# A change to a kernel

A Trainium2 kernel in Tile for eight cores. Each change is traced through the code before it is run; then its result is given, and at the end why.

## The inputs

From the reference program:

~~~python
D_MODEL = 1024
BATCH = 1
SEQ = 2048
DEPTH = 1
N_META = 16
RWKV_HEADS = 8
RWKV_HEAD_DIM = 64
RWKV_DIM = RWKV_HEADS * RWKV_HEAD_DIM
DECAY_LORA = 64
AAA_LORA = 64
GATE_LORA = 128
RWKV_GN_EPS = RWKV_HEAD_DIM * 1e-5
ATTN_Q_HEADS = 8
ATTN_KV_HEADS = 2
ATTN_HEAD_DIM = 64
ATTN_GROUP = ATTN_Q_HEADS // ATTN_KV_HEADS
ATTN_DIM = ATTN_Q_HEADS * ATTN_HEAD_DIM
KV_DIM = ATTN_KV_HEADS * ATTN_HEAD_DIM
WINDOW = 128
BLOCK = 128
REL_BUCKETS = 32
REL_MAX_EXACT = 16
REL_MAX_DIST = 128
D_FF = 2816
CONV_WIDTH = 3
NORM_EPS = 1e-6
MASK_VALUE = -1e30
RWKV_IN = 3 * RWKV_DIM + DECAY_LORA + AAA_LORA + GATE_LORA
ATTN_IN = ATTN_DIM + 2 * KV_DIM
IN_DIM = RWKV_IN + ATTN_IN
MIX_DIM = RWKV_DIM + ATTN_DIM
kernel_name = "hymba_rwkv7_swa_convffn_layer"
_first_inputs = setup_float32
_narrow_inputs = setup_float32
~~~

## The kernel

This version passes the check below. Parts that the changes do not touch are left out, as marked.

~~~python
import math
import numpy as np
import concourse.bass as bass
from concourse import mybir
from concourse.expressions import smax, smin
from concourse.libnrt import ArmIdentity
from concourse.replica_groups import get_dma_mask_from_physical
from concourse.kernels.custom_comms.mesh import tile_mesh_allgather_device
F32 = mybir.dt.float32
BF = mybir.dt.bfloat16
ACT = mybir.ActivationFunctionType
ALU = mybir.AluOpType
AX = mybir.AxisListType
GROUP = [list(range(8))]
T = 258
C = 43
NCH = 6
CA = 86
HALO = 128
MCOL = HALO + T
NU = 402
NEG = -1e30
WB = 304
WM = 624
def input_shard_spec():
    return {}
def _bf(a):
    import ml_dtypes
    return np.ascontiguousarray(np.asarray(a, np.float32).astype(ml_dtypes.bfloat16))
def _bucket(d):
    d = np.maximum(d, 0)
    df = np.maximum(d, 16).astype(np.float32)
    large = 16 + (np.log(df / np.float32(16)) / np.float32(math.log(8.0)) * np.float32(16)).astype(np.int32)
    large = np.minimum(large, 31)
    return np.where(d < 16, d, large)
def _consts():
    i128 = np.arange(128)
    cols = {}
    parts = []
    off = 0
    def add(name, arr):
        nonlocal off
        full = np.zeros((128, arr.shape[1]), np.float32)
        full[: arr.shape[0]] = arr
        cols[name] = (off, arr.shape[0], arr.shape[1])
        off += arr.shape[1]
        parts.append(full)
    add("ident", np.eye(128))
    blk = (i128[:, None] // 64 == i128[None] // 64).astype(np.float32)
# ... lines 50 to 54 left out
    t = np.arange(C)[None]
    def st2(m):
        full = np.zeros((128, m.shape[1]))
        full[0:C] = m
        full[64:64 + C] = m
        return full
# ... lines 61 to 84 left out
def kernel(tc, ins, outs):
    nc = tc.nc
    out = outs[0]
    V, S, G, PE = nc.vector, nc.scalar, nc.gpsimd, nc.tensor
    cols, carr, _ = _consts()
    NCC = carr.shape[1]
    const_d = nc.inline_tensor(_bf(carr), name="kconst")
# ... lines 92 to 94 left out
    flag_d = nc.inline_tensor(pc, name="kflag")
# ... lines 96 to 102 left out
    rst_d = nc.inline_tensor(_bf(rs_m.reshape(128, 4 * T)), name="krst")
    scr_b = nc.dram_tensor("scr_b", [8, WB + WM], BF)
    out_mine = nc.dram_tensor("out_mine", [T, 1024], BF)
    out_all = nc.dram_tensor("out_all", [8 * T, 1024], BF)
    pid = nc.partition_id()
# ... lines 108 to 110 left out
    with es:
        sb = es.enter_context(tc.sbuf_pool(name="sb", bufs=1))
        wp = es.enter_context(tc.sbuf_pool(name="wp", bufs=1))
# ... lines 114 to 116 left out
        ch1 = ch1s.enter_context(tc.sbuf_pool(name="ch1", bufs=1, reuse_waits="tile"))
        tmp = sb = nrms.enter_context(tc.sbuf_pool(name="nrm", bufs=1, reuse_waits="tile"))
        def P(dt=F32):
            return psp.tile([128, 512 if dt == F32 else 1024], dt, name="ps", tag="ps", bufs=5)
        def PA(dt=F32):
            return psp.tile([128, 512 if dt == F32 else 1024], dt, name="pa", tag="pa", bufs=3)
        def per(shape, dt, name):
            return sb.tile(shape, dt, name=name, tag=name, bufs=1)
        def pc1(shape, dt, name):
            return ch1.tile(shape, dt, name=name, tag=name, bufs=1)
        def keep(shape, dt, name):
            return sbp.tile(shape, dt, name=name, tag=name, bufs=1)
# ... lines 129 to 131 left out
        EPS = {1024e-6: 0, 64e-6: 1, 64 * 64e-5: 2}
        def rsq(o, i, eps, op):
            if op == ALU.max:
                S.activation(o, i, ACT.Abs_reciprocal_sqrt)
            else:
                S.activation(o, i, ACT.Abs_reciprocal_sqrt, bias=epsc[0:o.shape[0], EPS[eps]:EPS[eps] + 1])
        cst = keep([128, NCC], BF, "cst")
        nc.scalar.dma_start(cst[:], const_d[:, :])
        def K(name):
            o, p, w = cols[name]
            return cst[0:p, o:o + w]
        ident = K("ident")
        flag = keep([128, 2], F32, "flag")
        nc.gpsimd.dma_start(flag[:], flag_d[bass.ds(pid, 1), :, :].rearrange("a p c -> (a p) c"))
        rst = keep([128, 4 * T], BF, "rst")
        xr = [tmp.tile([128, 1024], BF, name=f"xr{i}", tag=f"xr{i}", bufs=1) for i in range(4)]
        h0 = smax(pid * T - 144, 0)
        m0 = smax(pid * T - 16, 0)
        mt16 = tmp.tile([16, 1024], BF, name="mt16", bufs=1)
        nc.sync.dma_start(xr[1][0:16, :], x[bass.ds(m0, 16), :])
        nc.sync.dma_start(xr[1][16:128, :], x[bass.ds(pid * T, 112), :])
        nc.sync.dma_start(mt16[:], ins["meta_tokens"][:, :])
        nc.sync.dma_start(xr[2][:], x[bass.ds(pid * T + 112, 128), :])
        nc.sync.dma_start(xr[3][0:2, :], x[bass.ds(pid * T + 240, 2), :])
        nc.sync.dma_start(xr[3][2:18, :], ins["meta_tokens"][:, :])
        nc.sync.dma_start(xr[0][:], x[bass.ds(h0, 128), :])
        wi = ins["w_in"][0].rearrange("(k p) n -> p k n", p=128)
        wic = [None] * 5
        for i in (3, 1, 0, 2, 4):
            wic[i] = wp.tile([128, 8, 512], BF, name=f"wi{i}", tag="w", bufs=6)
            nc.sync.dma_start(wic[i][:], wi[:, :, 512 * i:512 * i + 512])
        def w_in(k, a, b):
            i = a // 512
            return wic[i][:, k, a - 512 * i:b - 512 * i]
        vrow = tmp.tile([60, 128], BF, name="vrow", bufs=1)
        VR = {}
        r0 = 0
        for nm, n in (("shift_mu", 14), ("decay_w0", 4), ("aaa_a0", 4), ("k_k", 4), ("k_a", 4), ("r_k", 4),
                      ("lnx_w", 4), ("lnx_b", 4), ("norm1_w", 8), ("norm2_w", 8)):
            VR[nm] = r0
            src = ins[nm][0]
            if nm == "r_k":
                src = src.flatten()
            nc.scalar.dma_start(vrow[r0:r0 + n, :], src.rearrange("(n p) -> n p", p=128))
            r0 += n
        for nm in ("q_norm_w", "k_norm_w"):
            VR[nm] = r0
            for hh in range(2):
                nc.scalar.dma_start(vrow[r0:r0 + 1, 64 * hh:64 * hh + 64], ins[nm][0:1, :])
            r0 += 1
        crow = [tmp.tile([88, 128], BF, name=f"crow{i}", bufs=1) for i in range(2)]
        for i in range(2):
            nc.scalar.dma_start(crow[0][44 * i:44 * i + 44, :], ins["conv_w"][0, i].rearrange("(n p) -> n p", p=128))
        nc.scalar.dma_start(crow[1][0:44, :], ins["conv_w"][0, 2].rearrange("(n p) -> n p", p=128))
        nc.scalar.dma_start(crow[1][44:88, :], ins["conv_b"][0].rearrange("(n p) -> n p", p=128))
        lora = keep([128, 512], BF, "lora")
        nc.scalar.dma_start(lora[0:64, :], ins["decay_up"][0])
        nc.scalar.dma_start(lora[64:128, :], ins["aaa_up"][0])
        gup = keep([128, 512], BF, "gup")
        nc.scalar.dma_start(gup[:], ins["gate_up"][0])
        nc.scalar.dma_start(rst[:], rst_d[:, :])
        relb0 = per([33, 8], BF, "relb0")
        V.memset(relb0[32:33, :], 1.0)
        nc.scalar.dma_start(relb0[0:32, :], ins["rel_bias"][:, :])
        snk0 = per([128, 8], BF, "snk0")
        nc.scalar.dma_start(snk0[:], ins["sinks"][0:1, :].partition_broadcast(128))
        relb = per([33, 8], BF, "relb")
        snk = keep([128, 8], BF, "snk")
        for o_, i_ in ((relb, relb0), (snk, snk0)):
# ... lines 201 to 203 left out
        for i in range(2):
            woc.append(wp.tile([128, 8, 512], BF, name=f"wo{i}", tag="w", bufs=6))
# ... lines 206 to 208 left out
        for i in range(11):
            wt = wp.tile([128, 8, 2, 256], BF, name=f"wu{i}", tag="w", bufs=6)
# ... lines 211 to 213 left out
        vec = keep([128, 60], F32, "vec")
        ps = P(dt=BF)
        PE.transpose(ps[:, 0:60], vrow[:], ident[0:60, 0:60])
        V.tensor_copy(vec[:], ps[:, 0:60])
        cvec = keep([128, 176], F32, "cvec")
        for i in range(2):
            ps = P(dt=BF)
            PE.transpose(ps[:, 0:88], crow[i][:], ident[0:88, 0:88])
            V.tensor_copy(cvec[:, 88 * i:88 * i + 88], ps[:, 0:88])
        def vc(nm, i=0):
            o = VR[nm] + i
            return vec[:, o:o + 1]
        def vr(nm, n):
            return vec[:, VR[nm]:VR[nm] + n]
        omu = keep([128, 14], F32, "omu")
        V.tensor_scalar(omu[:], vr("shift_mu", 14), -1.0, 1.0, ALU.mult, ALU.add)
        w0h = keep([128, 8], F32, "w0h")
        V.tensor_scalar(w0h[:], vec[:, VR["decay_w0"]:VR["decay_w0"] + 8], 0.5, None, ALU.mult)
        kas = keep([128, 8], F32, "kas")
        V.tensor_scalar(kas[:, 0:4], vr("k_a", 4), 0.5, None, ALU.mult)
        V.tensor_scalar(kas[:, 4:8], vr("k_a", 4), -0.5, 1.0, ALU.mult, ALU.add)
        n32 = keep([128, 16], F32, "n32")
        V.tensor_scalar(n32[:], vec[:, VR["norm1_w"]:VR["norm1_w"] + 16], 32.0, None, ALU.mult)
        lw8 = keep([128, 4], F32, "lw8")
        V.tensor_scalar(lw8[:], vr("lnx_w", 4), 8.0, None, ALU.mult)
        kn8 = keep([128, 1], F32, "kn8")
        V.tensor_scalar(kn8[:], vc("k_norm_w"), 8.0, None, ALU.mult)
        snkn = keep([128, 8], F32, "snkn")
        V.tensor_scalar(snkn[:], snk[:], -1.0, None, ALU.mult)
        bv = tmp.tile([8, WB + WM], BF, name="bv", bufs=1)
        o_oh = cols["onehot"][0]
        for a, b in ((0, 512), (512, WB + WM)):
            ps = P()
            PE.matmul(ps[0:8, 0:b - a], relb[:], cst[0:33, o_oh + a:o_oh + b], start=True, stop=True)
            V.tensor_copy(bv[:, a:b], ps[0:8, 0:b - a])
        nc.gpsimd.dma_start(scr_b[:, :], bv[:])
        mtz = tmp.tile([16, 1024], BF, name="mtz", bufs=1)
# ... lines 251 to 253 left out
        uT = pc1([128, 8, NU], BF, "uT")
# ... lines 255 to 258 left out
        for i in (1, 2, 3, 0):
            n = rows[i]
            ssq = tmp.tile([128, 1], F32, name="ssq", tag="ssq", bufs=4)
            scr = tmp.tile([128, 1024], BF, name="scrx", tag="scrx", bufs=2)
            S.activation(scr[0:n, :], xr[i][0:n, :], ACT.Square, accum_out=ssq[0:n, :])
            rs = tmp.tile([128, 1], F32, name="rs", tag="rs", bufs=4)
            rsq(rs[0:n, :], ssq[0:n, :], 1024e-6, ALU.add)
            xn = tmp.tile([128, 1024], BF, name=f"xn{i}", tag=f"xn{i}", bufs=1)
            V.tensor_scalar(xn[0:n, :], xr[i][0:n, :], rs[0:n, :], None, ALU.mult)
            xs.append((i, xn))
        for i, xn in xs:
            n = rows[i]
            for kh in range(2):
# ... lines 272 to 275 left out
                V.tensor_tensor(uT[:, 4 * kh:4 * kh + 4, coff[i]:coff[i] + n], pv[:, :, 0:n],
                                n32[:, 4 * kh:4 * kh + 4].unsqueeze(2).to_broadcast([128, 4, n]), ALU.mult)
        for i in (1, 2, 3):
            n = 2 if i == 3 else 128
# ... lines 280 to 286 left out
        tmp = sb = e2s.enter_context(tc.sbuf_pool(name="e2", bufs=2, reuse_waits="tile"))
        pm = per([128, 14, T], BF, "pm")
        for m in (12, 13, 4, 5, 6, 7, 0, 1, 2, 3, 8, 9, 10, 11):
            ps = P()
# ... lines 291 to 293 left out
            tm = tmp.tile([128, T], F32, name="tm", tag="tm", bufs=3)
            S.activation(tm[:], ps[:, 1:T + 1], ACT.Copy, scale=omu[:, m:m + 1])
            V.scalar_tensor_tensor(pm[:, m, :], ps[:, 0:T], vc("shift_mu", m), tm[:], ALU.mult, ALU.add)
        rT, kT, vT = pm[:, 0:4, :], pm[:, 4:8, :], pm[:, 8:12, :]
        th_w = tmp.tile([128, T], BF, name="th_w", bufs=1)
        S.activation(th_w[0:64, :], pm[0:64, 12, :], ACT.Tanh)
        V.tensor_copy(th_w[64:128, :], pm[64:128, 12, :])
        sg = tmp.tile([128, T], BF, name="sg", bufs=1)
# ... lines 302 to 305 left out
        for i in range(4):
# ... lines 307 to 310 left out
            PE.matmul(ps[:, 0:T], lora[64:128, 128 * i:128 * i + 128], th_w[64:128, :], start=True, stop=True)
            S.activation(ta[:, i, :], ps[:, 0:T], ACT.Tanh, bias=w0h[:, 4 + i:5 + i], scale=0.5)
        gT = pc1([128, 4, T], BF, "gT")
        for i in range(4):
            ps = P()
            PE.matmul(ps[:, 0:T], gup[:, 128 * i:128 * i + 128], sg[:], start=True, stop=True)
            S.copy(gT[:, i, :], ps[:, 0:T])
        qn = pc1([128, 4, T], BF, "qn")
        for i in range(4):
# ... lines 320 to 323 left out
            q2 = tmp.tile([128, NU], BF, name="q2", tag="q2", bufs=1)
            S.activation(q2[:, 0:T], ps[:, 0:T], ACT.Square)
            qs = tmp.tile([128, NU], F32, name="qs", tag="qs", bufs=1)
# ... lines 327 to 329 left out
            rq = tmp.tile([128, NU], F32, name="rq", tag="rq", bufs=1)
            rsq(rq[:, 0:T], ps2[:, 0:T], 64e-6, ALU.add)
            V.tensor_tensor(qn[:, i, :], qs[:, 0:T], rq[:, 0:T], ALU.mult)
        kn = pc1([128, 2, NU], BF, "kn")
        wkd = per([128, 8, 2, 128], BF, "wkd")
        for dd in range(2):
            G.tensor_copy(wkd[:, :, :, 64 * dd:64 * dd + 64], wic[4][:, :, 256:384].rearrange("p k (g d) -> p k g d", g=2))
        for g in range(2):
# ... lines 338 to 340 left out
            q2 = tmp.tile([128, NU], BF, name="q2", tag="q2", bufs=1)
            S.activation(q2[:], ps[:, 0:NU], ACT.Square)
            qs = tmp.tile([128, NU], F32, name="qs", tag="qs", bufs=1)
# ... lines 344 to 346 left out
            rq = tmp.tile([128, NU], F32, name="rq", tag="rq", bufs=1)
            rsq(rq[:], ps2[:, 0:NU], 64e-6, ALU.add)
            V.tensor_tensor(kn[:, g, :], qs[:], rq[:], ALU.mult)
        vtok = []
        for j in range(3):
            if j < 2:
                uv = tmp.tile([128, 8, 102], BF, name="uv", tag="uv", bufs=1)
# ... lines 354 to 357 left out
            for (src, o, n) in ((uT, 86 * j, 128), (uv, 0, 102)):
# ... lines 359 to 361 left out
                vt = ch1.tile([128, 128], BF, name=f"vtok{j}{n}", tag=f"vtok{j}{n}", bufs=1)
                S.copy(vt[0:n, :], ps[0:n, 0:128])
                vtok.append(vt)
        f4 = lambda t_: t_.rearrange("p a b -> p (a b)")
        q4 = lambda t_: t_.rearrange("p a (c s) -> p a c s", c=NCH)
        CD = math.exp(-0.5) * 0.5
        lwt = tw
        V.tensor_scalar(f4(lwt), f4(tw), -CD, -CD, ALU.mult, ALU.add)
        cs = per([128, 4 * T], F32, "cs")
        V.tensor_tensor_scan(cs[:], rst[:], f4(lwt), 0.0, ALU.mult, ALU.add)
        cs4 = cs[:].rearrange("p (a c s) -> p a c s", a=4, c=NCH)
        ep = per([128, 4, NCH, C + 1], BF, "ep")
        V.memset(ep[:, :, :, 0:1], 1.0)
        Dend = pc1([128, 4, NCH], F32, "Dend")
        S.activation(Dend[:], cs4[:, :, :, C - 1], ACT.Exp)
        Dcu = pc1([128, 4 * NCH], F32, "Dcu")
        G.tensor_copy(Dcu[:].rearrange("p (c a) -> p c a", a=4), Dend[:].rearrange("p a c -> p c a"))
        em = per([128, 4, NCH, C], BF, "em")
        S.activation(em[:].rearrange("p a c s -> p (a c s)"), cs[:], ACT.Exp, scale=-1.0)
        S.activation(ep[:].rearrange("p a c s -> p (a c) s")[:, :, 1:C + 1], cs[:].rearrange("p (x s) -> p x s", s=C), ACT.Exp)
        kkr = per([128, 4, T], BF, "kkr")
        for i in range(4):
            V.tensor_scalar(kkr[:, i, :], kT[:, i, :], vc("k_k", i), None, ALU.mult)
        sq = tmp.tile([128, 4, T], BF, name="sq", tag="sq4", bufs=2)
        V.tensor_tensor(f4(sq[:]), f4(kkr[:]), f4(kkr[:]), ALU.mult)
        rn = per([128, 4, T], F32, "rn")
        for i in range(4):
            ps = P()
            PE.matmul(ps[:, 0:T], K("blk"), sq[:, i, :], start=True, stop=True)
            rsq(rn[:, i, :], ps[:, 0:T], 1e-24, ALU.max)
        kk = kkr
        V.scalar_tensor_tensor(f4(kk[:]), f4(rn[:]), 1e12, f4(kkr[:]), ALU.min, ALU.mult)
        SP = 21
        ARf = pc1([128, 4 * NCH * 2 * C + SP], BF, "AR")
        btf = pc1([128, 4 * T + SP], BF, "bt")
        ktf = pc1([128, 4 * T + SP], BF, "kt")
        bhf = pc1([128, 4 * T + SP], BF, "bh")
        khf = pc1([128, 4 * T + SP], BF, "kh_")
        for t_ in (ARf, btf, ktf, bhf, khf):
            G.memset(t_[:, t_.shape[1] - SP:], 0.0)
        AR = ARf[:, 0:8 * T].rearrange("p (a c x s) -> p a c x s", a=4, c=NCH, x=2)
        bt, kt, bh, kh_ = (t_[:, 0:4 * T].rearrange("p (a c s) -> p a c s", a=4, c=NCH) for t_ in (btf, ktf, bhf, khf))
        V.scalar_tensor_tensor(AR[:, :, :, 0, :].rearrange("p a c s -> p (a c) s"),
                               f4(kk[:]).rearrange("p (x s) -> p x s", s=C), -1.0,
                               ep[:, :, :, 0:C].rearrange("p a c s -> p (a c) s"), ALU.mult, ALU.mult)
        V.tensor_tensor(AR[:, :, :, 1, :], q4(rT), ep[:, :, :, 1:C + 1], ALU.mult)
        sga = tmp.tile([128, 4, T], BF, name="sga", tag="sq4", bufs=2)
        V.tensor_scalar(f4(sga[:]), f4(ta[:]), 0.5, 0.5, ALU.mult, ALU.add)
        V.tensor_tensor(f4(sga[:]), f4(sga[:]), f4(kk[:]), ALU.mult)
        V.tensor_tensor(btf[:, 0:4 * T], f4(sga[:]), em[:].rearrange("p a c s -> p (a c s)"), ALU.mult)
        k2 = per([128, 4, T], BF, "k2")
        for i in range(4):
            V.tensor_scalar(k2[:, i, :], ta[:, i, :], kas[:, i:i + 1], kas[:, 4 + i:5 + i], ALU.mult, ALU.add)
        V.tensor_tensor(f4(k2[:]), f4(k2[:]), f4(kT), ALU.mult)
        V.tensor_tensor(ktf[:, 0:4 * T], f4(k2[:]), em[:].rearrange("p a c s -> p (a c s)"), ALU.mult)
        Db = Dend[:].unsqueeze(3).to_broadcast([128, 4, NCH, C])
        V.tensor_tensor(bh, bt, Db, ALU.mult)
        V.tensor_tensor(kh_, kt, Db, ALU.mult)
        brk = tmp.tile([128, 4, T], BF, name="brk", tag="sq4", bufs=2)
        for i in range(4):
            V.scalar_tensor_tensor(brk[:, i, :], rT[:, i, :], vc("r_k", i), k2[:, i, :], ALU.mult, ALU.mult)
        bvl = pc1([128, 4, T], BF, "bvl")
        for i in range(4):
            ps = P()
            PE.matmul(ps[:, 0:T], K("blk"), brk[:, i, :], start=True, stop=True)
            V.tensor_tensor(bvl[:, i, :], ps[:, 0:T], vT[:, i, :], ALU.mult)
            V.tensor_scalar(bvl[:, i, :], bvl[:, i, :], vc("lnx_b", i), None, ALU.add)
        NU4 = 4 * NCH
        hs2 = [slice(0, 64), slice(64, 128)]
        hc2 = [slice(0, C), slice(64, 64 + C)]
        RHS = pc1([128, NU4, 128], BF, "RHS")
        tokl = {}
        for nm in ("bh", "kh", "v"):
            tokl[nm] = pc1([128, NU4, 64], BF, "tok_" + nm)
        pmf = f4(pm[:])
        for g in range(3):
            for q_i, nm in enumerate(("a", "v", "bh", "kh")):
                ps = P(dt=BF)
                pv = ps[:, 0:512].rearrange("p (u d) -> p u d", u=8)
                for i in range(8):
                    c, a = 2 * g + i // 4, i % 4
                    u = a * NCH + c
                    src, o = {"a": (ARf, 2 * u * C), "bh": (bhf, u * C), "kh": (khf, u * C), "v": (pmf, (8 + a) * T + C * c)}[nm]
                    for hs in hs2:
                        PE.transpose(pv[hs, i, :], src[hs, o:o + 64], ident[hs, hs])
                dst = RHS[:, 8 * g:8 * g + 8, 0:64] if nm == "a" else tokl[nm][:, 8 * g:8 * g + 8, :]
                if q_i % 2 == 0:
                    S.copy(dst, pv)
                else:
                    V.tensor_copy(dst, pv)
        AM = pc1([128, NU4, 5 * C], BF, "AM")
        e2s.close()
        tmp = sb = ch2s.enter_context(tc.sbuf_pool(name="ch2", bufs=2, reuse_waits="tile"))
# ... lines 455 to 457 left out
        for v in range(12):
            ps = PA()
            pv = ps[:, 0:10 * C].rearrange("p (w s) -> p w s", w=2)
            for w in range(2):
                un = 2 * v + w
                c, a = un // 4, un % 4
                u = a * NCH + c
                for hs in hs2:
                    ar = ARf[hs, 2 * u * C:2 * u * C + 2 * C]
                    PE.matmul(pv[hs, w, 0:2 * C], btf[hs, u * C:u * C + 64], ar, start=True, stop=True)
                    PE.matmul(pv[hs, w, 2 * C:4 * C], ktf[hs, u * C:u * C + 64], ar, start=True, stop=True)
                    PE.matmul(pv[hs, w, 4 * C:5 * C], ARf[hs, 2 * u * C:2 * u * C + 64], btf[hs, u * C:u * C + C], start=True, stop=True)
            V.tensor_tensor(AM[:, 2 * v:2 * v + 2, :], pv, K("maskA").unsqueeze(1).to_broadcast([128, 2, 5 * C]), ALU.mult)
        for g in range(3):
            ps = PA()
            pv = ps[:, :].rearrange("p (u d) -> p u d", u=8)
            for i in range(8):
                u = 8 * g + i
                for hs, hc in zip(hs2, hc2):
                    PE.matmul(pv[hs, i, :], AM[hc, u, 2 * C:2 * C + 64], tokl["v"][hc, u, :], start=True, stop=True)
# ... lines 478 to 481 left out
        XTf = [tmp.tile([128, 8 * C + SP], BF, name=f"XT{g}", tag=f"XT{g}", bufs=1) for g in range(3)]
        Yf = [tmp.tile([128, 8 * C + SP], BF, name=f"Y{g}", tag=f"Y{g}", bufs=1) for g in range(3)]
        X = [AM[:, 8 * g:8 * g + 8, 4 * C:5 * C] for g in range(3)]
        XT, Y1 = ([t_[:, 0:8 * C].rearrange("p (u s) -> p u s", u=8) for t_ in L] for L in (XTf, Yf))
# ... lines 486 to 492 left out
        for lv in range(1, 6):
            def mm8(L, R):
                ps = PA()
                pv = ps[:, 0:8 * C].rearrange("p (u s) -> p u s", u=8)
                for i in range(8):
                    for hs, hc in zip(hs2, hc2):
                        PE.matmul(pv[hs, i, :], L(hc, i), R[hc, i, :], start=True, stop=True)
                return pv
            for g in range(3):
                pv = mm8(lambda hc, i: AM[hc, 8 * g + i, 0:64], X[g])
                V.tensor_tensor(Y1[g], pv, bc8(mlev[:, lv, :]), ALU.mult)
                pv = mm8(lambda hc, i: Yf[g][hc, i * C:i * C + 64], XT[g])
                if lv < 5:
                    pv2 = mm8(lambda hc, i: XTf[g][hc, i * C:i * C + 64], Y1[g])
# ... lines 507 to 513 left out
        WZ = per([128, NU4, 128], BF, "WZ")
        for v in range(6):
            ps = PA()
            pv = ps[:, :].rearrange("p (u s) -> p u s", u=4)
            for i in range(4):
                u = 4 * v + i
                for hs, hc in zip(hs2, hc2):
                    PE.matmul(pv[hs, i, :], XTf[u // 8][hc, (u % 8) * C:(u % 8) * C + 64], RHS[hc, u, :], start=True, stop=True)
# ... lines 522 to 525 left out
        MU = per([128, NCH, 4, 128], BF, "MU")
        MT = per([128, NCH, 4, 64], BF, "MT")
        QT = per([128, NU4, C], BF, "QT")
        YL = per([128, NU4, C], BF, "YL")
        def bank4(w):
            ps = PA()
            return ps[:, 0:4 * w].rearrange("p (a d) -> p a d", a=4)
        def mm4(pv, L, R, **kw):
            for a in range(4):
                for hs in hs2:
                    PE.matmul(pv[hs, a, :], L[hs, a, :], R[hs, a, :], **(kw or dict(start=True, stop=True)))
# ... lines 537 to 553 left out
        PP = per([128, 3, 4, 128], BF, "PP")
        PT = per([128, 3, 4, 64], BF, "PT")
# ... lines 556 to 565 left out
        pv = bank4(128)
# ... lines 567 to 569 left out
        pv = bank4(128)
# ... lines 571 to 591 left out
        tmp = sb = ats.enter_context(tc.sbuf_pool(name="at", bufs=1, reuse_waits="tile"))
# ... lines 593 to 603 left out
        for j in range(3):
            qc = slice(CA * j, CA * j + CA)
            mx = tmp.tile([CA, 8], F32, name="mx", tag="mx", bufs=2)
# ... lines 607 to 622 left out
            nm_ = tmp.tile([CA, 8], F32, name="nm_", tag="nm_", bufs=2)
            V.scalar_tensor_tensor(nm_[:], mx[:], -1.0, snkn[0:CA, :], ALU.mult, ALU.min)
            den = tmp.tile([CA, 8], F32, name="den", tag="den", bufs=2)
            es_ = tmp.tile([CA, 8], F32, name="es_", tag="es_", bufs=2)
            V.tensor_tensor(mx[:], nm_[:], snk[0:CA, :], ALU.add)
            S.activation(es_[:], mx[:], ACT.Exp)
            Pb = tmp.tile([CA, 8, 230], BF, name="Pb", tag="Pb", bufs=2)
# ... lines 630 to 632 left out
            rden = tmp.tile([CA, 8], F32, name="rden", tag="rden", bufs=2)
            V.reciprocal(rden[:].rearrange("p (g x q) -> p g q x", g=2, q=2), den[:].rearrange("p (g q x) -> p g q x", g=2, q=2))
            pT = []
            for part, (o, n) in enumerate(((0, 128), (128, 102))):
# ... lines 637 to 640 left out
                pt = tmp.tile([128, 8, CA], BF, name=f"pT{part}", tag=f"pT{part}", bufs=2)
# ... lines 642 to 650 left out
            ob = tmp.tile([CA, 8, 64], BF, name="ob", tag="ob", bufs=2)
# ... lines 652 to 658 left out
        tmp = sb = ch2
# ... lines 660 to 694 left out
        for a in range(4):
            ps = P()
            PE.matmul(ps[:, 0:T], K("center"), yT[:, a, :], start=True, stop=True)
            y2 = tmp.tile([128, T], BF, name="y2", tag="y2", bufs=2)
            S.activation(y2[:], ps[:, 0:T], ACT.Square)
            yc = tmp.tile([128, T], F32, name="yc", tag="yc", bufs=2)
# ... lines 701 to 703 left out
            rv = tmp.tile([128, T], F32, name="rv", tag="rv", bufs=2)
# ... lines 705 to 712 left out
        tmp = sb = late
        w_dn = late.tile([128, 22, 1024], BF, name="w_dn")
# ... lines 715 to 718 left out
        s2 = tmp.tile([128, 8, T], BF, name="s2", bufs=1)
# ... lines 720 to 725 left out
        ps = P()
        for f in range(8):
            PE.matmul(ps[:, 0:T], K("ones"), s2[:, f, :], start=(f == 0), stop=(f == 7))
        rs2 = tmp.tile([128, T], F32, name="rs2", bufs=1)
# ... lines 730 to 737 left out
        V.memset(tails[:, 0, :], 0.0)
        def cw(t_, m):
            return cvec[:, 44 * t_ + m:44 * t_ + m + 1]
        for i in range(22):
            hc = []
            for m in (i, 22 + i):
# ... lines 744 to 746 left out
                hs_ = tmp.tile([128, T], BF, name="hs_", tag="hs_", bufs=4)
# ... lines 748 to 750 left out
                ac = tmp.tile([128, T - 2], BF, name="ac", tag="ac", bufs=4)
# ... lines 752 to 755 left out
            si = tmp.tile([128, T - 2], BF, name="si", tag="si", bufs=3)
# ... lines 757 to 771 left out
        NP = 4
        oT = per([128, 8, T], BF, "oT")
        fin = per([CA, NP, 3, 256], BF, "fin")
        recv = per([CA, NP, 7, 3, 256], BF, "recv")
        fin5 = fin[:].rearrange("p n j (b d) -> p n j b d", b=2)
        pas = {ArmIdentity(k, n=128).logical: ArmIdentity(k, n=128).pa for k in range(128)}
        with tc.collective(replica_groups=GROUP, shared_outs=[recv[:]], sems=NP) as cc:
            for f in range(8):
# ... lines 780 to 783 left out
                ps = P(dt=BF)
                pv = ps[0:CA, 0:384].rearrange("p (j d) -> p j d", j=3)
                for j in range(3):
                    PE.transpose(pv[:, j, :], oT[:, f, CA * j:CA * j + CA], ident)
                S.copy(fin5[:, f // 2, :, f % 2, :], pv)
# ... lines 789 to 805 left out
~~~

## The check

Each version is built for the chip and then run in the instruction-level simulator with its race detector on. The run must end, and the outputs must be finite and agree with the reference within bounds. A version can fail by a data race, a semaphore race, a deadlock, NaN or inf, wrong values, a read of memory that it has not written, or a refusal by the build. The simulator fills memory that was never written with NaN and refuses most reads of bytes that still belong to an earlier tile. Tile gives a tile its slot at its first write; tiles of one tag take their slots in the order in which the code first writes them, while other ready work may be reordered; a deadlock over slots is found when the kernel is built.

## Change 1, to the kernel above

~~~diff
--- before.py
+++ after.py
@@ -136,65 +136,68 @@
             else:
                 S.activation(o, i, ACT.Abs_reciprocal_sqrt, bias=epsc[0:o.shape[0], EPS[eps]:EPS[eps] + 1])
         cst = keep([128, NCC], BF, "cst")
-        nc.scalar.dma_start(cst[:], const_d[:, :])
+        NC1 = cols["J"][0]
         def K(name):
             o, p, w = cols[name]
             return cst[0:p, o:o + w]
         ident = K("ident")
-        flag = keep([128, 2], F32, "flag")
-        nc.gpsimd.dma_start(flag[:], flag_d[bass.ds(pid, 1), :, :].rearrange("a p c -> (a p) c"))
-        rst = keep([128, 4 * T], BF, "rst")
+        wi = ins["w_in"][0].rearrange("(k p) n -> p k n", p=128)
+        wic = [None] * 5
+        for i in (3, 1, 0, 2, 4):
+            wic[i] = wp.tile([128, 8, 512], BF, name=f"wi{i}", tag="w", bufs=6)
+        def w_in(k, a, b):
+            i = a // 512
+            return wic[i][:, k, a - 512 * i:b - 512 * i]
         xr = [tmp.tile([128, 1024], BF, name=f"xr{i}", tag=f"xr{i}", bufs=1) for i in range(4)]
         h0 = smax(pid * T - 144, 0)
         m0 = smax(pid * T - 16, 0)
         mt16 = tmp.tile([16, 1024], BF, name="mt16", bufs=1)
-        nc.sync.dma_start(xr[1][0:16, :], x[bass.ds(m0, 16), :])
+        nc.scalar.dma_start(cst[:, 0:NC1], const_d[:, 0:NC1])
+        nc.sync.dma_start(mt16[:], ins["meta_tokens"][:, :])
+        nc.sync.dma_start(xr[3][2:18, :], ins["meta_tokens"][:, :])
+        nc.scalar.dma_start(xr[1][0:16, :], x[bass.ds(m0, 16), :])
         nc.sync.dma_start(xr[1][16:128, :], x[bass.ds(pid * T, 112), :])
-        nc.sync.dma_start(mt16[:], ins["meta_tokens"][:, :])
+        flag = keep([128, 2], F32, "flag")
+        nc.scalar.dma_start(flag[:], flag_d[bass.ds(pid, 1), :, :].rearrange("a p c -> (a p) c"))
         nc.sync.dma_start(xr[2][:], x[bass.ds(pid * T + 112, 128), :])
-        nc.sync.dma_start(xr[3][0:2, :], x[bass.ds(pid * T + 240, 2), :])
-        nc.sync.dma_start(xr[3][2:18, :], ins["meta_tokens"][:, :])
+        nc.scalar.dma_start(xr[3][0:2, :], x[bass.ds(pid * T + 240, 2), :])
         nc.sync.dma_start(xr[0][:], x[bass.ds(h0, 128), :])
-        wi = ins["w_in"][0].rearrange("(k p) n -> p k n", p=128)
-        wic = [None] * 5
+        lora = keep([128, 512], BF, "lora")
+        gup = keep([128, 512], BF, "gup")
+        rst = keep([128, 4 * T], BF, "rst")
         for i in (3, 1, 0, 2, 4):
-            wic[i] = wp.tile([128, 8, 512], BF, name=f"wi{i}", tag="w", bufs=6)
             nc.sync.dma_start(wic[i][:], wi[:, :, 512 * i:512 * i + 512])
-        def w_in(k, a, b):
-            i = a // 512
-            return wic[i][:, k, a - 512 * i:b - 512 * i]
-        vrow = tmp.tile([60, 128], BF, name="vrow", bufs=1)
+        nc.scalar.dma_start(lora[0:64, :], ins["decay_up"][0])
+        nc.scalar.dma_start(lora[64:128, :], ins["aaa_up"][0])
+        nc.scalar.dma_start(rst[:], rst_d[:, :])
+        nc.scalar.dma_start(cst[:, NC1:], const_d[:, NC1:])
+        nc.scalar.dma_start(gup[:], ins["gate_up"][0])
+        vrow = [tmp.tile([34, 128], BF, name=f"vrow{i}", bufs=1) for i in range(2)]
         VR = {}
-        r0 = 0
-        for nm, n in (("shift_mu", 14), ("decay_w0", 4), ("aaa_a0", 4), ("k_k", 4), ("k_a", 4), ("r_k", 4),
-                      ("lnx_w", 4), ("lnx_b", 4), ("norm1_w", 8), ("norm2_w", 8)):
-            VR[nm] = r0
+        nv = [0, 0]
+        for nm, n, gi in (("norm1_w", 8, 0), ("shift_mu", 14, 0), ("decay_w0", 4, 0), ("aaa_a0", 4, 0), ("k_k", 4, 0),
+                          ("k_a", 4, 1), ("r_k", 4, 1), ("lnx_w", 4, 1), ("lnx_b", 4, 1), ("norm2_w", 8, 1)):
+            r0 = nv[gi]
+            VR[nm] = r0 + 34 * gi
             src = ins[nm][0]
             if nm == "r_k":
                 src = src.flatten()
-            nc.scalar.dma_start(vrow[r0:r0 + n, :], src.rearrange("(n p) -> n p", p=128))
-            r0 += n
+            nc.gpsimd.dma_start(vrow[gi][r0:r0 + n, :], src.rearrange("(n p) -> n p", p=128))
+            nv[gi] += n
         for nm in ("q_norm_w", "k_norm_w"):
-            VR[nm] = r0
+            VR[nm] = nv[1] + 34
             for hh in range(2):
-                nc.scalar.dma_start(vrow[r0:r0 + 1, 64 * hh:64 * hh + 64], ins[nm][0:1, :])
-            r0 += 1
-        crow = [tmp.tile([88, 128], BF, name=f"crow{i}", bufs=1) for i in range(2)]
-        for i in range(2):
-            nc.scalar.dma_start(crow[0][44 * i:44 * i + 44, :], ins["conv_w"][0, i].rearrange("(n p) -> n p", p=128))
-        nc.scalar.dma_start(crow[1][0:44, :], ins["conv_w"][0, 2].rearrange("(n p) -> n p", p=128))
-        nc.scalar.dma_start(crow[1][44:88, :], ins["conv_b"][0].rearrange("(n p) -> n p", p=128))
-        lora = keep([128, 512], BF, "lora")
-        nc.scalar.dma_start(lora[0:64, :], ins["decay_up"][0])
-        nc.scalar.dma_start(lora[64:128, :], ins["aaa_up"][0])
-        gup = keep([128, 512], BF, "gup")
-        nc.scalar.dma_start(gup[:], ins["gate_up"][0])
-        nc.scalar.dma_start(rst[:], rst_d[:, :])
+                nc.gpsimd.dma_start(vrow[1][nv[1]:nv[1] + 1, 64 * hh:64 * hh + 64], ins[nm][0:1, :])
+            nv[1] += 1
         relb0 = per([33, 8], BF, "relb0")
         V.memset(relb0[32:33, :], 1.0)
-        nc.scalar.dma_start(relb0[0:32, :], ins["rel_bias"][:, :])
+        nc.gpsimd.dma_start(relb0[0:32, :], ins["rel_bias"][:, :])
         snk0 = per([128, 8], BF, "snk0")
-        nc.scalar.dma_start(snk0[:], ins["sinks"][0:1, :].partition_broadcast(128))
+        nc.gpsimd.dma_start(snk0[:], ins["sinks"][0:1, :].partition_broadcast(128))
+        crow = [tmp.tile([88, 128], BF, name=f"crow{i}", bufs=1) for i in range(2)]
+        nc.gpsimd.dma_start(crow[0][:], ins["conv_w"][0, 0:2].rearrange("i (n p) -> (i n) p", p=128))
+        nc.gpsimd.dma_start(crow[1][0:44, :], ins["conv_w"][0, 2].rearrange("(n p) -> n p", p=128))
+        nc.gpsimd.dma_start(crow[1][44:88, :], ins["conv_b"][0].rearrange("(n p) -> n p", p=128))
         relb = per([33, 8], BF, "relb")
         snk = keep([128, 8], BF, "snk")
         for o_, i_ in ((relb, relb0), (snk, snk0)):
@@ -211,15 +214,12 @@
             for hh in range(2):
                 nc.sync.dma_start(wt[:, :, hh, :], wu[:, :, hh, 256 * i:256 * i + 256])
             wus.append(wt)
-        vec = keep([128, 60], F32, "vec")
-        ps = P(dt=BF)
-        PE.transpose(ps[:, 0:60], vrow[:], ident[0:60, 0:60])
-        V.tensor_copy(vec[:], ps[:, 0:60])
-        cvec = keep([128, 176], F32, "cvec")
+        vec = keep([128, 62], F32, "vec")
         for i in range(2):
+            n = nv[i]
             ps = P(dt=BF)
-            PE.transpose(ps[:, 0:88], crow[i][:], ident[0:88, 0:88])
-            V.tensor_copy(cvec[:, 88 * i:88 * i + 88], ps[:, 0:88])
+            PE.transpose(ps[:, 0:n], vrow[i][0:n, :], ident[0:n, 0:n])
+            V.tensor_copy(vec[:, 34 * i:34 * i + n], ps[:, 0:n])
         def vc(nm, i=0):
             o = VR[nm] + i
             return vec[:, o:o + 1]
@@ -233,20 +233,12 @@
         V.tensor_scalar(kas[:, 0:4], vr("k_a", 4), 0.5, None, ALU.mult)
         V.tensor_scalar(kas[:, 4:8], vr("k_a", 4), -0.5, 1.0, ALU.mult, ALU.add)
         n32 = keep([128, 16], F32, "n32")
-        V.tensor_scalar(n32[:], vec[:, VR["norm1_w"]:VR["norm1_w"] + 16], 32.0, None, ALU.mult)
+        V.tensor_scalar(n32[:, 0:8], vr("norm1_w", 8), 32.0, None, ALU.mult)
+        V.tensor_scalar(n32[:, 8:16], vr("norm2_w", 8), 32.0, None, ALU.mult)
         lw8 = keep([128, 4], F32, "lw8")
         V.tensor_scalar(lw8[:], vr("lnx_w", 4), 8.0, None, ALU.mult)
         kn8 = keep([128, 1], F32, "kn8")
         V.tensor_scalar(kn8[:], vc("k_norm_w"), 8.0, None, ALU.mult)
-        snkn = keep([128, 8], F32, "snkn")
-        V.tensor_scalar(snkn[:], snk[:], -1.0, None, ALU.mult)
-        bv = tmp.tile([8, WB + WM], BF, name="bv", bufs=1)
-        o_oh = cols["onehot"][0]
-        for a, b in ((0, 512), (512, WB + WM)):
-            ps = P()
-            PE.matmul(ps[0:8, 0:b - a], relb[:], cst[0:33, o_oh + a:o_oh + b], start=True, stop=True)
-            V.tensor_copy(bv[:, a:b], ps[0:8, 0:b - a])
-        nc.gpsimd.dma_start(scr_b[:, :], bv[:])
         mtz = tmp.tile([16, 1024], BF, name="mtz", bufs=1)
         V.tensor_scalar(mtz[:], mt16[:], flag[0:16, 0:1], None, ALU.mult)
         V.scalar_tensor_tensor(xr[1][0:16, :], xr[1][0:16, :], flag[0:16, 1:2], mtz[:], ALU.mult, ALU.add)
@@ -275,6 +267,20 @@
                     PE.transpose(pv[:, k, 0:n], xn[0:n, 128 * (4 * kh + k):128 * (4 * kh + k + 1)], ident[0:n, 0:n])
                 V.tensor_tensor(uT[:, 4 * kh:4 * kh + 4, coff[i]:coff[i] + n], pv[:, :, 0:n],
                                 n32[:, 4 * kh:4 * kh + 4].unsqueeze(2).to_broadcast([128, 4, n]), ALU.mult)
+        cvec = keep([128, 176], F32, "cvec")
+        for i in range(2):
+            ps = P(dt=BF)
+            PE.transpose(ps[:, 0:88], crow[i][:], ident[0:88, 0:88])
+            V.tensor_copy(cvec[:, 88 * i:88 * i + 88], ps[:, 0:88])
+        snkn = keep([128, 8], F32, "snkn")
+        V.tensor_scalar(snkn[:], snk[:], -1.0, None, ALU.mult)
+        bv = tmp.tile([8, WB + WM], BF, name="bv", bufs=1)
+        o_oh = cols["onehot"][0]
+        for a, b in ((0, 512), (512, WB + WM)):
+            ps = P()
+            PE.matmul(ps[0:8, 0:b - a], relb[:], cst[0:33, o_oh + a:o_oh + b], start=True, stop=True)
+            V.tensor_copy(bv[:, a:b], ps[0:8, 0:b - a])
+        nc.gpsimd.dma_start(scr_b[:, :], bv[:])
         for i in (1, 2, 3):
             n = 2 if i == 3 else 128
             for kh in range(2):
@@ -286,7 +292,10 @@
         nrms.close()
         tmp = sb = e2s.enter_context(tc.sbuf_pool(name="e2", bufs=2, reuse_waits="tile"))
         pm = per([128, 14, T], BF, "pm")
-        for m in (12, 13, 4, 5, 6, 7, 0, 1, 2, 3, 8, 9, 10, 11):
+        f4 = lambda t_: t_.rearrange("p a b -> p (a b)")
+        q4 = lambda t_: t_.rearrange("p a (c s) -> p a c s", c=NCH)
+        rT, kT, vT = pm[:, 0:4, :], pm[:, 4:8, :], pm[:, 8:12, :]
+        def proj(m):
             ps = P()
             for k in range(8):
                 PE.matmul(ps[:, 0:T + 1], w_in(k, 128 * m, 128 * m + 128), uT[:, k, HALO - 1:HALO + T],
@@ -294,7 +303,8 @@
             tm = tmp.tile([128, T], F32, name="tm", tag="tm", bufs=3)
             S.activation(tm[:], ps[:, 1:T + 1], ACT.Copy, scale=omu[:, m:m + 1])
             V.scalar_tensor_tensor(pm[:, m, :], ps[:, 0:T], vc("shift_mu", m), tm[:], ALU.mult, ALU.add)
-        rT, kT, vT = pm[:, 0:4, :], pm[:, 4:8, :], pm[:, 8:12, :]
+        proj(12)
+        proj(13)
         th_w = tmp.tile([128, T], BF, name="th_w", bufs=1)
         S.activation(th_w[0:64, :], pm[0:64, 12, :], ACT.Tanh)
         V.tensor_copy(th_w[64:128, :], pm[64:128, 12, :])
@@ -310,60 +320,6 @@
             ps = P()
             PE.matmul(ps[:, 0:T], lora[64:128, 128 * i:128 * i + 128], th_w[64:128, :], start=True, stop=True)
             S.activation(ta[:, i, :], ps[:, 0:T], ACT.Tanh, bias=w0h[:, 4 + i:5 + i], scale=0.5)
-        gT = pc1([128, 4, T], BF, "gT")
-        for i in range(4):
-            ps = P()
-            PE.matmul(ps[:, 0:T], gup[:, 128 * i:128 * i + 128], sg[:], start=True, stop=True)
-            S.copy(gT[:, i, :], ps[:, 0:T])
-        qn = pc1([128, 4, T], BF, "qn")
-        for i in range(4):
-            ps = P()
-            for k in range(8):
-                PE.matmul(ps[:, 0:T], w_in(k, 1792 + 128 * i, 1920 + 128 * i), uT[:, k, HALO:HALO + T],
-                          start=(k == 0), stop=(k == 7))
-            q2 = tmp.tile([128, NU], BF, name="q2", tag="q2", bufs=1)
-            S.activation(q2[:, 0:T], ps[:, 0:T], ACT.Square)
-            qs = tmp.tile([128, NU], F32, name="qs", tag="qs", bufs=1)
-            S.activation(qs[:, 0:T], ps[:, 0:T], ACT.Copy, scale=vc("q_norm_w"))
-            ps2 = P()
-            PE.matmul(ps2[:, 0:T], K("blk"), q2[:, 0:T], start=True, stop=True)
-            rq = tmp.tile([128, NU], F32, name="rq", tag="rq", bufs=1)
-            rsq(rq[:, 0:T], ps2[:, 0:T], 64e-6, ALU.add)
-            V.tensor_tensor(qn[:, i, :], qs[:, 0:T], rq[:, 0:T], ALU.mult)
-        kn = pc1([128, 2, NU], BF, "kn")
-        wkd = per([128, 8, 2, 128], BF, "wkd")
-        for dd in range(2):
-            G.tensor_copy(wkd[:, :, :, 64 * dd:64 * dd + 64], wic[4][:, :, 256:384].rearrange("p k (g d) -> p k g d", g=2))
-        for g in range(2):
-            ps = P()
-            for k in range(8):
-                PE.matmul(ps[:, 0:NU], wkd[:, k, g, :], uT[:, k, :], start=(k == 0), stop=(k == 7))
-            q2 = tmp.tile([128, NU], BF, name="q2", tag="q2", bufs=1)
-            S.activation(q2[:], ps[:, 0:NU], ACT.Square)
-            qs = tmp.tile([128, NU], F32, name="qs", tag="qs", bufs=1)
-            S.activation(qs[:], ps[:, 0:NU], ACT.Copy, scale=kn8[:])
-            ps2 = P()
-            PE.matmul(ps2[:, 0:NU], K("blk"), q2[:], start=True, stop=True)
-            rq = tmp.tile([128, NU], F32, name="rq", tag="rq", bufs=1)
-            rsq(rq[:], ps2[:, 0:NU], 64e-6, ALU.add)
-            V.tensor_tensor(kn[:, g, :], qs[:], rq[:], ALU.mult)
-        vtok = []
-        for j in range(3):
-            if j < 2:
-                uv = tmp.tile([128, 8, 102], BF, name="uv", tag="uv", bufs=1)
-                G.tensor_copy(uv[:, :, 0:86], uT[:, :, 86 * j + 128:86 * j + 214])
-                G.tensor_copy(uv[:, :, 86:102], uT[:, :, MCOL:NU])
-            else:
-                uv = uT[:, :, 300:NU]
-            for (src, o, n) in ((uT, 86 * j, 128), (uv, 0, 102)):
-                ps = P()
-                for k in range(8):
-                    PE.matmul(ps[0:n, 0:128], src[:, k, o:o + n], w_in(k, 2432, 2560), start=(k == 0), stop=(k == 7))
-                vt = ch1.tile([128, 128], BF, name=f"vtok{j}{n}", tag=f"vtok{j}{n}", bufs=1)
-                S.copy(vt[0:n, :], ps[0:n, 0:128])
-                vtok.append(vt)
-        f4 = lambda t_: t_.rearrange("p a b -> p (a b)")
-        q4 = lambda t_: t_.rearrange("p a (c s) -> p a c s", c=NCH)
         CD = math.exp(-0.5) * 0.5
         lwt = tw
         V.tensor_scalar(f4(lwt), f4(tw), -CD, -CD, ALU.mult, ALU.add)
@@ -379,6 +335,13 @@
         em = per([128, 4, NCH, C], BF, "em")
         S.activation(em[:].rearrange("p a c s -> p (a c s)"), cs[:], ACT.Exp, scale=-1.0)
         S.activation(ep[:].rearrange("p a c s -> p (a c) s")[:, :, 1:C + 1], cs[:].rearrange("p (x s) -> p x s", s=C), ACT.Exp)
+        for m in (4, 5, 6, 7, 0, 1, 2, 3, 8, 9, 10, 11):
+            proj(m)
+        gT = pc1([128, 4, T], BF, "gT")
+        for i in range(4):
+            ps = P()
+            PE.matmul(ps[:, 0:T], gup[:, 128 * i:128 * i + 128], sg[:], start=True, stop=True)
+            S.copy(gT[:, i, :], ps[:, 0:T])
         kkr = per([128, 4, T], BF, "kkr")
         for i in range(4):
             V.tensor_scalar(kkr[:, i, :], kT[:, i, :], vc("k_k", i), None, ALU.mult)
@@ -426,6 +389,53 @@
             PE.matmul(ps[:, 0:T], K("blk"), brk[:, i, :], start=True, stop=True)
             V.tensor_tensor(bvl[:, i, :], ps[:, 0:T], vT[:, i, :], ALU.mult)
             V.tensor_scalar(bvl[:, i, :], bvl[:, i, :], vc("lnx_b", i), None, ALU.add)
+        qn = pc1([128, 4, T], BF, "qn")
+        for i in range(4):
+            ps = P()
+            for k in range(8):
+                PE.matmul(ps[:, 0:T], w_in(k, 1792 + 128 * i, 1920 + 128 * i), uT[:, k, HALO:HALO + T],
+                          start=(k == 0), stop=(k == 7))
+            q2 = tmp.tile([128, NU], BF, name="q2", tag="q2", bufs=1)
+            S.activation(q2[:, 0:T], ps[:, 0:T], ACT.Square)
+            qs = tmp.tile([128, NU], F32, name="qs", tag="qs", bufs=1)
+            S.activation(qs[:, 0:T], ps[:, 0:T], ACT.Copy, scale=vc("q_norm_w"))
+            ps2 = P()
+            PE.matmul(ps2[:, 0:T], K("blk"), q2[:, 0:T], start=True, stop=True)
+            rq = tmp.tile([128, NU], F32, name="rq", tag="rq", bufs=1)
+            rsq(rq[:, 0:T], ps2[:, 0:T], 64e-6, ALU.add)
+            V.tensor_tensor(qn[:, i, :], qs[:, 0:T], rq[:, 0:T], ALU.mult)
+        kn = pc1([128, 2, NU], BF, "kn")
+        wkd = per([128, 8, 2, 128], BF, "wkd")
+        for dd in range(2):
+            G.tensor_copy(wkd[:, :, :, 64 * dd:64 * dd + 64], wic[4][:, :, 256:384].rearrange("p k (g d) -> p k g d", g=2))
+        for g in range(2):
+            ps = P()
+            for k in range(8):
+                PE.matmul(ps[:, 0:NU], wkd[:, k, g, :], uT[:, k, :], start=(k == 0), stop=(k == 7))
+            q2 = tmp.tile([128, NU], BF, name="q2", tag="q2", bufs=1)
+            S.activation(q2[:], ps[:, 0:NU], ACT.Square)
+            qs = tmp.tile([128, NU], F32, name="qs", tag="qs", bufs=1)
+            S.activation(qs[:], ps[:, 0:NU], ACT.Copy, scale=kn8[:])
+            ps2 = P()
+            PE.matmul(ps2[:, 0:NU], K("blk"), q2[:], start=True, stop=True)
+            rq = tmp.tile([128, NU], F32, name="rq", tag="rq", bufs=1)
+            rsq(rq[:], ps2[:, 0:NU], 64e-6, ALU.add)
+            V.tensor_tensor(kn[:, g, :], qs[:], rq[:], ALU.mult)
+        vtok = []
+        for j in range(3):
+            if j < 2:
+                uv = tmp.tile([128, 8, 102], BF, name="uv", tag="uv", bufs=1)
+                G.tensor_copy(uv[:, :, 0:86], uT[:, :, 86 * j + 128:86 * j + 214])
+                G.tensor_copy(uv[:, :, 86:102], uT[:, :, MCOL:NU])
+            else:
+                uv = uT[:, :, 300:NU]
+            for (src, o, n) in ((uT, 86 * j, 128), (uv, 0, 102)):
+                ps = P()
+                for k in range(8):
+                    PE.matmul(ps[0:n, 0:128], src[:, k, o:o + n], w_in(k, 2432, 2560), start=(k == 0), stop=(k == 7))
+                vt = ch1.tile([128, 128], BF, name=f"vtok{j}{n}", tag=f"vtok{j}{n}", bufs=1)
+                S.copy(vt[0:n, :], ps[0:n, 0:128])
+                vtok.append(vt)
         NU4 = 4 * NCH
         hs2 = [slice(0, 64), slice(64, 128)]
         hc2 = [slice(0, C), slice(64, 64 + C)]
@@ -442,13 +452,20 @@
                     c, a = 2 * g + i // 4, i % 4
                     u = a * NCH + c
                     src, o = {"a": (ARf, 2 * u * C), "bh": (bhf, u * C), "kh": (khf, u * C), "v": (pmf, (8 + a) * T + C * c)}[nm]
-                    for hs in hs2:
+                    for hs, hc in zip(hs2, hc2):
                         PE.transpose(pv[hs, i, :], src[hs, o:o + 64], ident[hs, hs])
                 dst = RHS[:, 8 * g:8 * g + 8, 0:64] if nm == "a" else tokl[nm][:, 8 * g:8 * g + 8, :]
                 if q_i % 2 == 0:
                     S.copy(dst, pv)
                 else:
                     V.tensor_copy(dst, pv)
+        hb = [PA() for _ in range(3)]
+        for t_ in hb:
+            V.memset(t_[:], 0.0)
+        hb_n = [0]
+        def PH():
+            hb_n[0] += 1
+            return hb[hb_n[0] % 3]
         AM = pc1([128, NU4, 5 * C], BF, "AM")
         e2s.close()
         tmp = sb = ch2s.enter_context(tc.sbuf_pool(name="ch2", bufs=2, reuse_waits="tile"))
@@ -456,25 +473,25 @@
         G.tensor_tensor(Dd[:].rearrange("p c a d -> p (c a) d"), K("i64s").unsqueeze(1).to_broadcast([128, NU4, 64]),
                         Dcu[:].unsqueeze(2).to_broadcast([128, NU4, 64]), ALU.mult)
         for v in range(12):
-            ps = PA()
+            ps = PH()
             pv = ps[:, 0:10 * C].rearrange("p (w s) -> p w s", w=2)
             for w in range(2):
                 un = 2 * v + w
                 c, a = un // 4, un % 4
                 u = a * NCH + c
-                for hs in hs2:
+                for hs, hc in zip(hs2, hc2):
                     ar = ARf[hs, 2 * u * C:2 * u * C + 2 * C]
-                    PE.matmul(pv[hs, w, 0:2 * C], btf[hs, u * C:u * C + 64], ar, start=True, stop=True)
-                    PE.matmul(pv[hs, w, 2 * C:4 * C], ktf[hs, u * C:u * C + 64], ar, start=True, stop=True)
-                    PE.matmul(pv[hs, w, 4 * C:5 * C], ARf[hs, 2 * u * C:2 * u * C + 64], btf[hs, u * C:u * C + C], start=True, stop=True)
+                    PE.matmul(pv[hc, w, 0:2 * C], btf[hs, u * C:u * C + C], ar, start=True, stop=True)
+                    PE.matmul(pv[hc, w, 2 * C:4 * C], ktf[hs, u * C:u * C + C], ar, start=True, stop=True)
+                    PE.matmul(pv[hc, w, 4 * C:5 * C], ARf[hs, 2 * u * C:2 * u * C + C], btf[hs, u * C:u * C + C], start=True, stop=True)
             V.tensor_tensor(AM[:, 2 * v:2 * v + 2, :], pv, K("maskA").unsqueeze(1).to_broadcast([128, 2, 5 * C]), ALU.mult)
         for g in range(3):
-            ps = PA()
+            ps = PH()
             pv = ps[:, :].rearrange("p (u d) -> p u d", u=8)
             for i in range(8):
                 u = 8 * g + i
                 for hs, hc in zip(hs2, hc2):
-                    PE.matmul(pv[hs, i, :], AM[hc, u, 2 * C:2 * C + 64], tokl["v"][hc, u, :], start=True, stop=True)
+                    PE.matmul(pv[hc, i, :], AM[hc, u, 2 * C:3 * C], tokl["v"][hc, u, :], start=True, stop=True)
             S.copy(RHS[:, 8 * g:8 * g + 8, 64:128], pv)
         bc8 = lambda t_: t_.unsqueeze(1).to_broadcast([128, 8, C])
         i43 = K("i43")
@@ -492,18 +509,18 @@
             V.tensor_tensor(XT[g], AM[:, us, 0:C], bc8(K("mlev0T")), ALU.mult)
         for lv in range(1, 6):
             def mm8(L, R):
-                ps = PA()
+                ps = PH()
                 pv = ps[:, 0:8 * C].rearrange("p (u s) -> p u s", u=8)
                 for i in range(8):
                     for hs, hc in zip(hs2, hc2):
-                        PE.matmul(pv[hs, i, :], L(hc, i), R[hc, i, :], start=True, stop=True)
+                        PE.matmul(pv[hc, i, :], L(hc, i), R[hc, i, :], start=True, stop=True)
                 return pv
             for g in range(3):
-                pv = mm8(lambda hc, i: AM[hc, 8 * g + i, 0:64], X[g])
+                pv = mm8(lambda hc, i: AM[hc, 8 * g + i, 0:C], X[g])
                 V.tensor_tensor(Y1[g], pv, bc8(mlev[:, lv, :]), ALU.mult)
-                pv = mm8(lambda hc, i: Yf[g][hc, i * C:i * C + 64], XT[g])
+                pv = mm8(lambda hc, i: Yf[g][hc, i * C:i * C + C], XT[g])
                 if lv < 5:
-                    pv2 = mm8(lambda hc, i: XTf[g][hc, i * C:i * C + 64], Y1[g])
+                    pv2 = mm8(lambda hc, i: XTf[g][hc, i * C:i * C + C], Y1[g])
                     S.copy(XT[g], pv)
                     if g == 0:
                         V.tensor_copy(X[g], pv2)
@@ -513,12 +530,12 @@
                     S.copy(XT[g], pv)
         WZ = per([128, NU4, 128], BF, "WZ")
         for v in range(6):
-            ps = PA()
+            ps = PH()
             pv = ps[:, :].rearrange("p (u s) -> p u s", u=4)
             for i in range(4):
                 u = 4 * v + i
                 for hs, hc in zip(hs2, hc2):
-                    PE.matmul(pv[hs, i, :], XTf[u // 8][hc, (u % 8) * C:(u % 8) * C + 64], RHS[hc, u, :], start=True, stop=True)
+                    PE.matmul(pv[hc, i, :], XTf[u // 8][hc, (u % 8) * C:(u % 8) * C + C], RHS[hc, u, :], start=True, stop=True)
             if v % 2 == 0:
                 S.copy(WZ[:, 4 * v:4 * v + 4, :], pv)
             else:
@@ -776,16 +793,20 @@
         fin5 = fin[:].rearrange("p n j (b d) -> p n j b d", b=2)
         pas = {ArmIdentity(k, n=128).logical: ArmIdentity(k, n=128).pa for k in range(128)}
         with tc.collective(replica_groups=GROUP, shared_outs=[recv[:]], sems=NP) as cc:
+            def emit(f):
+                ps = P(dt=BF)
+                pv = ps[0:CA, 0:384].rearrange("p (j d) -> p j d", j=3)
+                for j in range(3):
+                    PE.transpose(pv[:, j, :], oT[:, f, CA * j:CA * j + CA], ident)
+                S.copy(fin5[:, f // 2, :, f % 2, :], pv)
             for f in range(8):
                 ps = P()
                 for k in range(22):
                     PE.matmul(ps[:, 0:T], w_dn[:, k, 128 * f:128 * f + 128], act[:, k, :], start=(k == 0), stop=(k == 21))
                 V.tensor_tensor(oT[:, f, :], ps[:, 0:T], h2[:, f, :], ALU.add)
-                ps = P(dt=BF)
-                pv = ps[0:CA, 0:384].rearrange("p (j d) -> p j d", j=3)
-                for j in range(3):
-                    PE.transpose(pv[:, j, :], oT[:, f, CA * j:CA * j + CA], ident)
-                S.copy(fin5[:, f // 2, :, f % 2, :], pv)
+                if f:
+                    emit(f - 1)
+            emit(7)
             for arm in tc.SwitchCoreId([mybir.EngineType.Pool, mybir.EngineType.SP], n=128):
                 rank = arm.logical % 8
                 root = pas[arm.logical - rank]
~~~

### Trace

1. The diff, hunk by hunk:
   - `cst` is loaded in two pieces split at `NC1 = cols["J"][0]`.
   - `flag`, `xr[1][0:16]` and `xr[3][0:2]` move to the scalar queue. The `wic` tile() calls move up, their DMAs stay on sync.
   - `vrow` becomes two [34,128] tiles with a new row order. The small loads go to gpsimd, and `crow[0]` becomes one DMA.
   - `vec` grows to 62 columns with two transposes. `n32` is written by two instructions.
   - `cvec`, `snkn`, `bv` and the `scr_b` store move below the `uT` loop.
   - `pm` is produced by `proj(m)`, called for 12 and 13 first and for the rest after `em`. `gT`, `qn`, `kn` and `vtok` move later.
   - Three PSUM tiles `hb` (tag "pa", bufs=3) are zeroed and rotated by `PH()`. Chunk matmuls write `hc` rows (43) instead of `hs` rows (64).
   - The output transposes lag one `f` behind, through `emit`.

2. Do the new `vec` offsets agree with every printed reader? Group 0 counts 8+14+4+4+4 = 34. Group 1 counts 4+4+4+4+8 = 24, and the two norms bring it to 26, so `nv=[34,26]`. Offsets: norm1_w 0, shift_mu 8, decay_w0 22, aaa_a0 26, k_k 30, k_a 34, r_k 38, lnx_w 42, lnx_b 46, norm2_w 50, q_norm_w 58, k_norm_w 59. The copies fill columns 0:34 and 34:60.

3. Two readers relied on adjacency. `w0h` reads eight columns from decay_w0: 22..29, which is decay_w0 followed by aaa_a0. `n32` used to read 16 from norm1_w; it now writes 0:8 from columns 0..7 and 8:16 from 50..57. Columns 60 and 61 are unwritten and no printed read reaches past 59. `vrow[1]` rows 26..33 are unwritten too, but the transpose takes `vrow[i][0:n, :]` with n=26.

4. Is the merged `crow[0]` load the same layout? D_FF is 2816, so one conv row has 5632 = 44·128 elements. `"i (n p) -> (i n) p"` over i=0,1 gives 88 rows, row 44·i+n, as the former two loads did.

5. Do the split and moved loads leave any bytes unwritten? `cst[:, 0:NC1]` and `cst[:, NC1:]` together cover NCC columns. Both precede the first `ident` or `onehot` read in program order, so Tile orders readers behind whichever piece they overlap. Where "J" stands is in left-out lines of `_consts`. `xr[3]` gets rows 0:2 from scalar and 2:18 from sync, disjoint. `xr[1]` gets 0:16 and 16:128, also disjoint.

6. Are the new queues legal? The Trainium skill's DMA page reserves transposes for SP/ACT and casts and accumulates for gpsimd; none of the moved loads transposes, and the tiles are BF as before. The `pid` offsets are now evaluated on the scalar engine. The offset is an expression lowered per engine; the printed code shows nothing restricting `pid` to sync and gpsimd.

7. Does the moved `bv`/`cvec` block outlive its pool? `crow` and `bv` belong to the `nrm` pool, and the block stands before `nrms.close()`. `relb` and `snk` are written earlier. `scr_b` is still stored before the attention stage. Growth is 256 bytes for `vrow` and 8 for `vec`.

8. Does delaying `qn` and `kn` block the weight ring "w" with six slots? Five `wic` and `wo0` fill them; `wo1` waits for the first of the `wic` tiles to be released. `wic[3]` spans columns 1536..2047, read by `proj(12)`, `proj(13)` and `qn` trips 0 and 1. Those need `uT` and the `wic` tiles, whose DMAs stand ahead of `wo1` on sync. No cycle results.

9. Does any read precede its `proj`? `th_w` reads `pm[:,12]`, and the gate stage uses 13; both are called first. The decay scan uses only `tw`, `rst` and `cs`. `kkr` reads `kT` after the loop over 4..7. `brk` reads `rT`, and `bvl` reads `vT`, both after the full loop. `sg` is still live for `gT`, with its own name and bufs=1. The order of sq, sga, brk in "sq4" is unchanged. `kn`, `qn` and `vtok` are complete before `e2s.close()`.

10. Can `hb` starve tag "pa"? Three tiles take all three slots at the memsets. Every printed use up to `WZ` is now `PH()`; the next `PA()` is in `bank4`, after the last WZ evacuation, when `hb` has no further accessor. Tile can release the slots there. The few lines left out around `Y1` initialisation do not show a `PA()`.

11. Does rotation lose a live result? `PH()` returns hb[1], hb[2], hb[0], and so on. In `mm8` at level 1, g=0: the Y1 product takes one bank, `pv` the next, `pv2` the third. Both `pv` and `pv2` are evacuated before the next call in program order reuses their banks. At level 5 only two calls per g occur, leaving more room. Matmuls reusing a bank conflict with its earlier reader, so Tile adds the wait.

12. Does a full 128-row read meet unwritten PSUM? Matmuls write rows 0:43 and 64:107. Rows 43:64 and 107:128 come from `V.memset(t_[:], 0.0)`, over all 512 fp32 columns. The Trainium skill's PSUM page says `first_mm` clears bits, not data, so those zeros survive every `start=True`. VectorE may write fp32 PSUM. No remaining `PH` matmul writes `hs`, so the zeros persist through different layouts (430, 512 and 344 columns).

13. Are matmul shapes consistent? For v=0, `btf[hs, u*C:u*C+C]` is K=64, M=43, and the output `pv[hc, w, 0:86]` is 43×86. The AM product: `AM[hc,u,2C:3C]` is K=43, M=43, against `tokl["v"][hc,u,:]` of 64. `mm8` is 43×43×43. Halves start at partitions 0 and 64, quadrants 0-1 against 2-3, so the two row tiles do not share a bank quadrant. Rows 43..63 of AM, XT and WZ are now zeros times finite masks: finite, where formerly spill columns stood. Valid rows keep their values.

14. Does lagged `emit` drop a piece? At f=0 nothing is emitted; f=1 emits 0; f=7 emits 6; `emit(7)` follows. `fin5[:, f//2, :, f%2, :]` is thus filled for all eight before the SwitchCoreId arms. Each trip uses at most two short-lived "ps" tiles of five.

15. Weighing: no fault followed from any step. The riskiest new access is the 128-row evacuation of `hb`, closed by `V.memset(t_[:], 0.0)` together with bits-only clearing. Residual doubt lies in `pid` offsets on the scalar queue and the unseen `_consts` entry. The forecast is a pass.

Verdict before the run: it passes the check (chance of passing: 86 in 100).

### Result

The version passed the check.

## Why change 1 passed

A near version read memory that it had not written, or went out of bounds:

~~~text
concourse.bass_interp.WorkerFailure: Worker process crashed during simulation: 1 (exit code 1), 2 (exit code 1), 3 (exit code 1), 4 (exit code 1), 5 (exit code 1), 6 (exit code 1), 7 (exit code 1), 8 (exit code 1)
Worker 1 raised RuntimeError: Attempt to read data for psum tensor pa_1087 (id: 85) accessed memory that's partially uninitialized
(The other workers' errors are in this exception's `raised`, and on stderr.)
~~~

From that version to this one:

~~~diff
--- before.py
+++ after.py
@@ -454,5 +454,5 @@
                     src, o = {"a": (ARf, 2 * u * C), "bh": (bhf, u * C), "kh": (khf, u * C), "v": (pmf, (8 + a) * T + C * c)}[nm]
                     for hs, hc in zip(hs2, hc2):
-                        PE.transpose(pv[hc, i, :], src[hs, o:o + C], ident[hs, hs])
+                        PE.transpose(pv[hs, i, :], src[hs, o:o + 64], ident[hs, hs])
                 dst = RHS[:, 8 * g:8 * g + 8, 0:64] if nm == "a" else tokl[nm][:, 8 * g:8 * g + 8, :]
                 if q_i % 2 == 0:
@@ -460,4 +460,11 @@
                 else:
                     V.tensor_copy(dst, pv)
+        hb = [PA() for _ in range(3)]
+        for t_ in hb:
+            V.memset(t_[:], 0.0)
+        hb_n = [0]
+        def PH():
+            hb_n[0] += 1
+            return hb[hb_n[0] % 3]
         AM = pc1([128, NU4, 5 * C], BF, "AM")
         e2s.close()
@@ -467,5 +474,5 @@
                         Dcu[:].unsqueeze(2).to_broadcast([128, NU4, 64]), ALU.mult)
         for v in range(12):
-            ps = PA()
+            ps = PH()
             pv = ps[:, 0:10 * C].rearrange("p (w s) -> p w s", w=2)
             for w in range(2):
@@ -480,5 +487,5 @@
             V.tensor_tensor(AM[:, 2 * v:2 * v + 2, :], pv, K("maskA").unsqueeze(1).to_broadcast([128, 2, 5 * C]), ALU.mult)
         for g in range(3):
-            ps = PA()
+            ps = PH()
             pv = ps[:, :].rearrange("p (u d) -> p u d", u=8)
             for i in range(8):
@@ -503,5 +510,5 @@
         for lv in range(1, 6):
             def mm8(L, R):
-                ps = PA()
+                ps = PH()
                 pv = ps[:, 0:8 * C].rearrange("p (u s) -> p u s", u=8)
                 for i in range(8):
@@ -524,5 +531,5 @@
         WZ = per([128, NU4, 128], BF, "WZ")
         for v in range(6):
-            ps = PA()
+            ps = PH()
             pv = ps[:, :].rearrange("p (u s) -> p u s", u=4)
             for i in range(4):
~~~

The change shrinks the chunk matmuls to 43 output rows per half, so `pv[hc, ...]` covers partitions 0–42 and 64–106. The evacuations still read all 128: `V.tensor_tensor(AM[:, 2 * v:2 * v + 2, :], pv, ...)` and `S.copy(RHS[:, 8 * g:8 * g + 8, 64:128], pv)`. Partitions 43–63 and 107–127 then have no matmul writer.

What keeps the read legal is `V.memset(t_[:], 0.0)` on the three `hb` tiles, together with `PH()` returning those same tiles every time. A fresh `PA()` would be a new tile with nothing in those rows. The PSUM page says `first_mm` clears written bits, not data, and that VectorE may write 4-byte PSUM, so the zeros stay through all reuses.

The near version took `ps = PA()` in these places and had no memset. Its run stopped with "psum tensor pa_1087 ... partially uninitialized". The tag "pa" fits a 128-row evacuation of a 43-row result; the message names no instruction, so the exact one is likely, not shown.

That version also had 43-row transposes, `PE.transpose(pv[hc, i, :], src[hs, o:o + C], ...)`, but those write a "ps" tile. This version restores 64 rows there, which fills every partition that `S.copy(dst, pv)` and `V.tensor_copy(dst, pv)` read.

On a chip. No chip run of this version is shown, and a pass in the simulator leaves that open.

The trace in hindsight. The forecast was right. Step 12 decided it, naming the unwritten rows and the memset; step 10 covered the slots of "pa".

Step 6 is false in one clause: it says that the tiles of the moved loads are BF, but `flag = keep([128, 2], F32, "flag")` is F32, and its load moved from gpsimd, which may cast, to scalar, which may not. The dtype of `flag_d` stands in left-out lines; that the build took the load is settled only by the pass.

Step 5 left the place of "J" to `_consts`; step 10 left the `Y1` lines open. The pass settles for the checker that the split load covers what is read, that `hb` causes no deadlock, and that `pid` offsets on the scalar queue build and run. Step 13 did not list the transposes into `RHS` and `tokl`, which change 1 leaves at 64 rows.

To carry over. When a matmul's output is cut to fewer partitions but its evacuation still reads all 128, find who writes the remaining PSUM rows of that very tile, and whether each new tile or only a reused one carries those bytes.
